# A change to a kernel

A Trainium2 kernel in raw Bass. Each change is traced through the code before it is run; then its result is given, and at the end why.

## The inputs

From the reference program:

~~~python
D_MODEL = 1024
BATCH = 1
SEQ = 1024
DEPTH = 2
DEC_BATCH = 1
DEC_SEQ = 64
PAST_LEN = 256
CHUNK = 64
HEAD_DIM = 64
ROPE_THETA = 10000.0
LN_EPS = 1e-5
D_FF = 4 * D_MODEL
A_WIDTH = D_MODEL // 2
A_GROUPS = 8
A_GROUP_DIM = A_WIDTH // A_GROUPS
A_CHUNK = 128
B_HEADS = (D_MODEL // 2) // HEAD_DIM
B_KV_HEADS = 2
B_GROUP = B_HEADS // B_KV_HEADS
B_WINDOW = 128
B_WIN_CHUNKS = B_WINDOW // CHUNK
C_HEADS = D_MODEL // HEAD_DIM
C_KV_HEADS = 4
C_GROUP = C_HEADS // C_KV_HEADS
IDX_HEADS = 4
IDX_DIM = 64
TOPK_MAX = 256
ATTN_QBLOCK = 128
N_EVEN = (DEPTH + 1) // 2
N_ODD = DEPTH // 2
ALPHA = (2.0 * DEPTH) ** 0.25
BETA = (8.0 * DEPTH) ** -0.25
B_Q = B_HEADS * HEAD_DIM
B_KV = B_KV_HEADS * HEAD_DIM
AB_IN = 2 * A_WIDTH + B_Q + 2 * B_KV
AB_OUT = A_WIDTH + B_Q
AB_SPLITS = (A_WIDTH, 2 * A_WIDTH, 2 * A_WIDTH + B_Q, 2 * A_WIDTH + B_Q + B_KV)
C_Q = C_HEADS * HEAD_DIM
C_KV = C_KV_HEADS * HEAD_DIM
C_QI = IDX_HEADS * IDX_DIM
C_OUT = C_Q
_drawn_inputs = setup_inputs
def setup_inputs(seed: int = 0) -> dict:
    key = jax.random.key(seed)
    ks = jax.random.split(key, 24)
    nrm = lambda k, shape, scale: jax.random.normal(k, shape, jnp.float32) * scale
    b_cache = min(B_WINDOW, PAST_LEN)
    return {
        "x_prompt": nrm(ks[0], (BATCH, SEQ, D_MODEL), 1.0),
        "x_sample": nrm(ks[1], (DEC_BATCH, DEC_SEQ, D_MODEL), 1.0),
        "cache_b_k": nrm(ks[2], (N_EVEN, DEC_BATCH, b_cache, B_KV_HEADS, HEAD_DIM), 1.0),
        "cache_b_v": nrm(ks[3], (N_EVEN, DEC_BATCH, b_cache, B_KV_HEADS, HEAD_DIM), 1.0),
        "cache_c_k": nrm(ks[4], (N_ODD, DEC_BATCH, PAST_LEN, C_KV_HEADS, HEAD_DIM), 1.0),
        "cache_c_v": nrm(ks[5], (N_ODD, DEC_BATCH, PAST_LEN, C_KV_HEADS, HEAD_DIM), 1.0),
        "cache_c_idx": nrm(ks[6], (N_ODD, DEC_BATCH, PAST_LEN, IDX_DIM), 1.0),
        "ab_w_in": nrm(ks[7], (N_EVEN, D_MODEL, AB_IN), D_MODEL ** -0.5),
        "a_ln_g": 1.0 + nrm(ks[8], (N_EVEN, A_WIDTH), 0.01),
        "a_ln_b": nrm(ks[9], (N_EVEN, A_WIDTH), 0.01),
        "a_ws": nrm(ks[10], (N_EVEN, A_GROUPS, A_CHUNK, A_CHUNK), A_CHUNK ** -0.5),
        "a_bs": 1.0 + nrm(ks[11], (N_EVEN, A_GROUPS, A_CHUNK), 0.01),
        "b_sinks": nrm(ks[12], (N_EVEN, B_HEADS), 0.5),
        "ab_w_out": nrm(ks[13], (N_EVEN, AB_OUT, D_MODEL), BETA * AB_OUT ** -0.5),
        "c_w_in": nrm(ks[14], (N_ODD, D_MODEL, C_IN), D_MODEL ** -0.5),
        "c_w_out": nrm(ks[15], (N_ODD, C_OUT, D_MODEL), BETA * C_OUT ** -0.5),
        "ln1_g": 1.0 + nrm(ks[16], (DEPTH, D_MODEL), 0.01),
        "ln1_b": nrm(ks[17], (DEPTH, D_MODEL), 0.01),
        "ln2_g": 1.0 + nrm(ks[18], (DEPTH, D_MODEL), 0.01),
        "ln2_b": nrm(ks[19], (DEPTH, D_MODEL), 0.01),
        "ff_w1": nrm(ks[20], (DEPTH, D_MODEL, D_FF), D_MODEL ** -0.5),
        "ff_w2": nrm(ks[21], (DEPTH, D_FF, D_MODEL), BETA * D_FF ** -0.5),
    }
def setup_inputs(seed=0):
    import zlib
    import numpy as np
    out = dict(_drawn_inputs(seed))
    spreads = {}
    factors = {'a_ln_g': 5.936,
     'a_ln_b': 5.743,
     'a_bs': 8.0,
     'b_sinks': 8.0,
     'ln1_g': 3.422,
     'ln1_b': 3.203,
     'ln2_g': 3.463,
     'ln2_b': 3.395,
     'cache_c_v': 2.927}
    for name, (base, spread) in spreads.items():
        noise = np.random.default_rng([zlib.crc32(name.encode()), seed]).standard_normal(out[name].shape)
        drawn = base * np.exp(spread * noise) if base else spread * noise
        out[name] = __import__('jax').numpy.asarray(drawn.astype(out[name].dtype))
    for name, factor in factors.items():
        out[name] = (out[name] * factor).astype(out[name].dtype)
    return out
~~~

## The kernel

This version passes the check below. Parts that the changes do not touch are left out, as marked.

~~~python
from contextlib import ExitStack
from functools import partial
import numpy as np
import concourse.bass as bass
from concourse import mybir
ALU = mybir.AluOpType
ACT = mybir.ActivationFunctionType
F32 = mybir.dt.float32
F32R = mybir.dt.float32r
I32 = mybir.dt.int32
P = 128
D = 1024
KT = D // P
SEQ = 1024
DEC = 64
# ... lines 16 to 18 left out
SAMPLE = NP_TILES
# ... lines 20 to 35 left out
C_HEADS = 16
C_KV = 4
IDX_HEADS = 4
C_Q = C_HEADS * HD
C_KVW = C_KV * HD
C_QI = IDX_HEADS * HD
C_IN = C_Q + 2 * C_KVW + C_QI + HD + IDX_HEADS
TOPK = 256
TOPK_SAMPLE = min(TOPK, (PAST + DEC) // 4)
COLS = 512
QUARTER = KT // 4
W_SLOTS = 5
FC = 256
N_FC = D_FF // FC
FT = FC // P
MASKED = -1e30
BARRED = -3.0e38
TAKEN = -3.3e38
LARGE = 3.0e38
LEAST_NORMAL = 2.0 ** -126
IDX_COL = C_Q + 2 * C_KVW
IDX_W = C_QI + HD + IDX_HEADS
C_ORDER = [0, 1, SAMPLE, 7, 6, 5, 4, 3, 2]
UNRANKED = 2
C_RANKED = C_ORDER[UNRANKED:]
KEY_SLOTS = NT + 2
OWN = NT + 1
def rows(t):
    return P if t < SAMPLE else DEC
def nkeys(t):
    return (t + 1) * P if t < SAMPLE else PAST + DEC
def key0(t):
# ... lines 68 to 74 stand in the diff
IDX_WIDTH = [max(nkeys(t) for t in C_RANKED[n::RING]) for n in range(RING)]
rows_of_slot = lambda sl: DEC if sl == OWN else P
LAST_TWO = [[t] for t in range(NT - 2)] + [range(NT - 2, NT)]
KEY_QUADS = [range(s0, min(s0 + 4, KEY_SLOTS)) for s0 in range(0, KEY_SLOTS, 4)]
def tok(t):
    return t * P, t * P + rows(t)
RANGES = [(0, 384), (384, 768), (768, TOK)]
class Room:
    def __init__(self, nc, tag, at, end=None):
        self.nc, self.tag, self.at, self.end = nc, tag, at, end or nc.sbuf_usable_end
    def take(self, name, shape, dtype=F32):
        size = 4 * int(np.prod(shape[1:]))
        line = 128 if size >= 512 else 32
        self.at = -(-self.at // line) * line
        x = self.nc.alloc_sbuf_tensor_at(self.tag + name, shape, dtype, offset=self.at)
        self.at += -(-size // 32) * 32
        assert self.at <= self.end, (self.tag, name, self.at - self.end)
        return x
    def from_here(self, tag):
        return Room(self.nc, tag, self.at, self.end)
def encoder(nc, aps):
    with ExitStack() as ctx:
        base = Room(nc, "", -(-nc.sbuf_base // 128) * 128)
        act_at = base.at
        A = base.take("act", [P, NT, D])
        ident = base.take("ident", [P, P])
        ident_r = base.take("ident_r", [P, P], F32R)
        ps = ctx.enter_context(nc.psum_tensor("psum", [P, 8, COLS], F32))
        x2_stored, y_stored = [ctx.enter_context(nc.semaphore(n)) for n in ("x2_stored", "y_stored")]
        x2_dram = nc.dram_tensor("x2_scratch", (TOK, D), F32, kind="Internal").ap()
        aps = dict(aps, x2=x2_dram)
        keep_b = base.from_here("b_")
        va = keep_b.take("va", [P, NT, A_WIDTH])
        kb = keep_b.take("k", [P, NT + 1, P])
        vb = keep_b.take("v", [P, NT + 1, P])
        keep_c = base.from_here("c_")
        kc = keep_c.take("k", [P, NT + 2, C_KVW])
        vc = keep_c.take("v", [P, NT + 2, C_KVW])
        ki = keep_c.take("k_idx", [P, NT + 2, 2 * HD])
        qi = keep_c.take("q_idx", [P, NT, C_QI])
        wi = keep_c.take("w_idx", [P, NT, IDX_HEADS])
        split = Room(nc, "", max(keep_b.at, keep_c.at))
        mhalf = split.take("minus_half", [P, 1])
        halves_at = split.at
        wide = split.from_here("layer_")
# ... lines 120 to 127 stand in the diff
        piece = 4 * QUARTER * COLS
        early_c = EarlyPieces(nc, ctx, "c_in_", [base.at + n * 4 * QUARTER * IDX_W for n in range(3)],
                              aps["c_w_in"], IDX_COL, IDX_W)
        early_0 = EarlyPieces(nc, ctx, "out0_", [w1_at + n * piece for n in range(4)], aps["ab_w_out"], 0, COLS)
        early_1 = EarlyPieces(nc, ctx, "out1_", [top_at - 2 * piece, top_at - piece, top_at], aps["c_w_out"], 0, COLS)
        block_ab_in(nc, aps, split.from_here("ab_in_"), keep_b.from_here("ab_in_"), A, xt, va, kb, vb, ident, ident_r, mhalf, ps)
        block_ab_mixer(nc, aps, split.from_here("ab_mix_"), A, va, kb, vb, ident, early_0, ps)
        block_layer(nc, aps, base.from_here("layer0_"), wide.from_here("layer0w_"), 0, aps["x"], aps["ab_w_out"], A,
# ... lines 136 to 142 stand in the diff
class Split:
    def __init__(self, room, columns):
        self.hi = room.take("xt_hi", [P, KT, columns], F32R)
        self.lo = room.take("xt_lo", [P, KT, TOK + DEC], F32R)
    def high(self, ks, t):
        a, b = tok(t)
        return self.hi[:, ks, a:b] if t < SAMPLE else self.lo[:, ks, TOK:TOK + DEC]
    def low(self, ks, t):
        a, b = tok(t)
        return self.lo[:, ks, a:b]
    def sample(self, k):
        return self.lo[:, k, SEQ:TOK + DEC]
class EarlyPieces:
    def __init__(self, nc, ctx, tag, places, w, c0, width):
        self.arrived = ctx.enter_context(nc.semaphore(tag + "early_arrived"))
        self.pieces = [nc.alloc_sbuf_tensor_at(tag + f"w_early{n}", [P, QUARTER, width], F32, offset=at)
                       for n, at in enumerate(places)]
        self.w, self.columns = w.rearrange("(k p) n -> p k n", p=P), slice(c0, c0 + width)
    def load(self, eng, n):
        eng.dma_start(self.pieces[n][:], self.w[:, QUARTER * n:QUARTER * (n + 1), self.columns]).then_inc(self.arrived, 16)
class Stream:
    def __init__(self, nc, c, tag, room, w, chunks, done, early=(), early_arrived=None):
        self.early, self.early_arrived = early, early_arrived
        self.n_early = len(early)
        self.w = w.rearrange("(k p) n -> p k n", p=P)
        self.chunks = chunks
        self.n = 4 * len(chunks)
        self.raw = room.take("w_raw", [P, 2, QUARTER, COLS], F32)
        self.hi = room.take("w_hi", [P, W_SLOTS, QUARTER, COLS], F32R)
        self.lo = room.take("w_lo", [P, W_SLOTS, QUARTER, COLS], F32R)
        self.arrived = [c(nc.semaphore(tag + f"w_arrived{i}")) for i in range(2)]
        self.hi_made = c(nc.semaphore(tag + "w_hi_made"))
# ... lines 175 to 180 left out
    def load(self, eng, n):
        if n < self.n_early:
            return
        j, q = divmod(n, 4)
        c0, w = self.chunks[j]
        if n >= self.n_early + 2:
            eng.wait_ge(self.lo_made, n - 1)
        eng.dma_start(self.raw_piece(n), self.w[:, QUARTER * q:QUARTER * q + QUARTER, c0:c0 + w]).then_inc(
            self.arrived[(n - self.n_early) % 2], 16)
# ... lines 190 to 255 left out
class Norm:
# ... lines 257 to 271 left out
    def load(self, eng):
        eng.dma_start(self.g[:], self.g_row.to_broadcast([P, self.width])).then_inc(self.loaded, 16)
        eng.dma_start(self.b[:], self.b_row.to_broadcast([P, self.width])).then_inc(self.loaded, 16)
# ... lines 275 to 320 left out
def block_ab_in(nc, aps, room, x_room, A, xt, va, kb, vb, ident, ident_r, mhalf, ps):
    tag = "ab_in_"
    banks = [ps[:, i] for i in range(8)]
    with ExitStack() as s:
# ... lines 325 to 352 left out
        def _(sp):
# ... lines 354 to 364 left out
            for n in (2, 3):
                st.load(sp, n)
            for t in range(2, NT):
                load_x(t)
            st.load(sp, 4)
            ln.load(sp)
            sp.dma_start(table[:, 0:NP_TILES], aps["rope"][0:SEQ].rearrange("(t p) c -> p t c", p=P)).then_inc(table_arrived, 16)
            sp.dma_start(table[0:DEC, SAMPLE], aps["rope"][SEQ:TOK]).then_inc(table_arrived, 16)
            for n in range(5, st.n):
                st.load(sp, n)
# ... lines 375 to 498 left out
def block_ab_mixer(nc, aps, room, A, va, kb, vb, ident, early, ps):
# ... lines 500 to 503 left out
    with ExitStack() as s:
        c = s.enter_context
        sb = lambda name, shape: room.take(name, shape)
# ... lines 507 to 514 left out
        S = sb("scores", [P, B_HEADS, 2 * P])
# ... lines 516 to 534 left out
        nkeys = lambda t: P if t == 0 else (2 * P if t < SAMPLE else P + DEC)
# ... lines 536 to 538 left out
        def kT_keys(t, half):
            flat = kT[half * HD:half * HD + HD].rearrange("p s k -> p (s k)")
            s0 = first_slot(t) * P
            return flat[:, s0:s0 + nkeys(t)]
        @block.sync
        def _(sp):
# ... lines 545 to 554 left out
            for n in range(len(early.pieces)):
                early.load(sp, n)
# ... lines 557 to 563 left out
        def _(act):
# ... lines 565 to 574 left out
            def softmax(t):
                r, nk = rows(t), nkeys(t)
# ... lines 577 to 607 left out
        def _(dve):
# ... lines 609 to 629 left out
            def scores(t):
                r, nk = rows(t), nkeys(t)
# ... lines 632 to 665 left out
        def _(pe):
# ... lines 667 to 694 left out
            def scores(t):
                r, nk = rows(t), nkeys(t)
# ... lines 697 to 746 left out
        self.A, self.hi, self.lo, self.ident, self.bank_of = A, hi, lo, ident, bank_of
# ... lines 748 to 767 left out
def block_layer(nc, aps, room, w_room, layer, resid, w_out, A, xw, xt, ident, mhalf, stored, early, ps, next_early=None):
    w1 = aps["ff_w1"][layer].rearrange("(k p) (n f) -> p k n f", p=P, f=FC)
    w2 = aps["ff_w2"][layer].rearrange("(n f p) d -> p n f d", p=P, f=FT)
    NR = len(RANGES)
    G1 = FT * NR
# ... lines 773 to 793 left out
    with ExitStack() as s:
        c = s.enter_context
        sb = lambda name, shape, dt=F32: room.take(name, shape, dt)
# ... lines 797 to 802 left out
        top = Room(nc, tag, w1_at)
        assert w_room.at <= top.at
        w1_hi, w1_lo = [top.take(n, [P, KT, FC], F32R) for n in ("w1_hi", "w1_lo")]
# ... lines 806 to 839 left out
        def _(sp):
# ... lines 841 to 847 left out
            for n in range(W_SLOTS + 2):
                st.load(sp, n)
                if n == 1:
                    ln1.load(sp)
# ... lines 852 to 857 left out
            for n in range(W_SLOTS + 2, st.n):
                st.load(sp, n)
# ... lines 860 to 862 left out
            ln2.load(sp)
# ... lines 864 to 866 left out
            if next_early is not None:
                sp.wait_ge(w1_lo_made, FT * N_FC)
                for n in range(len(next_early.pieces)):
                    next_early.load(sp, n)
# ... lines 871 to 891 left out
        def w1_high(act, i, f, wait):
            if f == 0:
                act.wait_ge(w1_in, 16 * i + 16)
            if wait:
                act.wait_ge(h_done, G1 * i - G1 + NR * (f + 1))
# ... lines 897 to 905 left out
        def w2_high_last(act, f):
            if f == 0:
                act.wait_ge(w2_in, 16 * N_FC)
            act.wait_ge(h_done, G1 * LAST + NR * (f + 1))
            act.copy(w2_place(w1_hi, f), w2_part(f)).then_inc(w2_hi_made, 1)
        def h_high(act, i, buf, f, settled=True):
            for n in range(NR):
                g = NR * f + n
# ... lines 914 to 993 left out
        def h_low(dve, i, buf, f):
            for n in range(NR):
                g = NR * f + n
# ... lines 997 to 1090 left out
        def first_group(pe, i, g):
            f, n = divmod(g, NR)
# ... lines 1093 to 1106 left out
        def second_product(pe, i, buf, prior, last=False):
            pe.wait_ge(w2_lo_made, i + 1)
            pe.wait_ge(h_lo_made, G1 * i + G1)
            for g in range(G2):
# ... lines 1111 to 1119 left out
                parts = [(buf, f, w2_hi[:, f, d], w2_lo[:, f, d]) for f in range(FT)]
                if last:
                    k = slice(j * COLS // P, (j + 1) * COLS // P)
                    parts += [(1 - buf, f, w2_place(w1_hi, f)[:, k], w2_place(w1_lo, f)[:, k]) for f in range(FT)]
                for n, (hb, f, high, low) in enumerate(parts):
# ... lines 1125 to 1127 left out
                    end = n == len(parts) - 1
# ... lines 1129 to 1151 left out
        def _(pe):
# ... lines 1153 to 1172 left out
            for n in range(NR):
# ... lines 1174 to 1178 left out
            for g in range(NR, G1):
# ... lines 1180 to 1203 left out
class Ranking:
    def __init__(self, nc, c, tag, first, idx, top8, wi, rel, where):
        self.first, self.idx, self.top8, self.wi, self.rel, self.where = first, idx, top8, wi, rel, where
# ... lines 1207 to 1213 left out
    def scored(self, m):
        w, nk = IDX_WIDTH[m % RING], nkeys(C_RANKED[m])
        return self.idx[m % RING][0:rows(C_RANKED[m]), w - nk:w]
    def relu(self, act, m, i):
        t, y = C_RANKED[m], self.count(m, i)
        r, nk = rows(t), nkeys(t)
# ... lines 1220 to 1228 left out
    def mix(self, dve, m, i):
        t, y, out = C_RANKED[m], self.count(m, i), self.scored(m)
        r, nk = rows(t), nkeys(t)
        dve.wait_ge(self.relu_done, y + 1)
        src, w = self.rel[0:r, i % 2, 0:nk], self.wi[0:r, t, i:i + 1]
# ... lines 1234 to 1242 left out
    def prompts(self, m):
        return sum(t < SAMPLE for t in C_RANKED[self.first:m + 1])
    def eight(self, m):
        return self.top8[0:rows(C_RANKED[m]), m % RING]
    def find(self, dve, ranks):
        for m in ranks:
            if m in self.last:
                dve.wait_ge(self.chain, self.last[m])
            elif C_RANKED[m] < SAMPLE:
# ... lines 1252 to 1257 left out
    def take(self, dve, ranks):
        self.find(dve, ranks)
        self.mark(dve, ranks)
# ... lines 1261 to 1263 left out
    def product(self, pe, out, q, m, ki_hh, ki_ll):
        t = C_RANKED[m]
        k0, nk = key0(t), nkeys(t)
# ... lines 1267 to 1272 left out
class Bisect:
    def __init__(self, nc, c, tag, room, scored, bits):
        self.scored, self.bits = scored, bits
# ... lines 1276 to 1280 left out
    def signs(self, act, i, k, junk):
        m = BISECTED[i]
        bias = 0.0 if k == 0 else self.bits[:, i:i + 1].bitcast(F32)
        if k >= 1:
            act.wait_ge(self.moved[i], k)
        act.activation(junk[:, 0:nkeys(C_RANKED[m])], self.scored(m), ACT.Sign, bias=bias, scale=-1.0,
                       accum_out=self.sums[:, i:i + 1]).then_inc(self.summed[i], 1)
    def move(self, dve, i, k):
        above = nkeys(C_RANKED[BISECTED[i]]) - 2 * TOPK
        bits, flip, bit = self.bits[:, i:i + 1], self.flip[:, i:i + 1], STEPS - 1 - k
# ... lines 1291 to 1294 left out
        if k == 0:
            ins = dve.tensor_scalar(bits, flip, 1 << (bit - 1), None, ALU.bitwise_xor)
        elif bit > 0:
            ins = dve.scalar_tensor_tensor(out=bits, in0=flip, scalar=1 << (bit - 1), in1=bits,
                                           op0=ALU.bitwise_xor, op1=ALU.bitwise_xor)
        else:
            ins = dve.tensor_tensor(bits, flip, bits, ALU.bitwise_xor)
        ins.then_inc(self.moved[i], 1)
class Cut:
    def __init__(self, nc, c, tag, sb, scored, bits):
        n = len(BISECTED)
        self.scored, self.bits = scored, bits
# ... lines 1307 to 1315 left out
    def settle(self, dve, junk):
        for i, m in enumerate(BISECTED):
            nk = nkeys(C_RANKED[m])
            ins = dve.tensor_scalar(junk[:, i, 0:nk], self.scored(m), self.bits[:, i:i + 1].bitcast(F32), None,
# ... lines 1320 to 1322 left out
        self.link(dve, dve.tensor_scalar(self.step[:], self.bits[:], 31, 1, ALU.arith_shift_right, ALU.bitwise_or))
        self.link(dve, dve.tensor_tensor(self.step[:], self.step[:], self.up[:], ALU.bitwise_and))
        self.link(dve, dve.tensor_tensor(self.bits[:], self.bits[:], self.step[:], ALU.add))
        self.link(dve, dve.tensor_scalar(self.up[:], self.bits[:], 0x7FFFFFFF, None, ALU.bitwise_and))
        self.link(dve, dve.tensor_scalar(self.normal[:], self.up[:].bitcast(F32), LEAST_NORMAL, None, ALU.is_ge))
        self.link(dve, dve.tensor_tensor(self.cut[:], self.bits[:].bitcast(F32), self.normal[:], ALU.mult))
    MASK_STEPS = 7
    def mask(self, dve, i, step, equal, counted):
        m = BISECTED[i]
        nk, scored, cut = nkeys(C_RANKED[m]), self.scored(m), self.cut[:, i:i + 1]
# ... lines 1333 to 1357 left out
def block_c_in(nc, aps, room, scratch, A, xt, kc, vc, ki, qi, wi, idx, top8, bits, ident_r, x2_stored, early, ps):
# ... lines 1359 to 1363 left out
    with ExitStack() as s:
# ... lines 1365 to 1375 left out
        qi_tok = scratch.take("q_idx_split", [P, SCORED_EARLY, IDX_HEADS, 2, HD], F32R)
        qiS = scratch.take("q_idx_stacked", [P, SCORED_EARLY, IDX_HEADS, P], F32R)
        item_out = lambda m, i: ps[0:rows(C_RANKED[m]), item_banks(m, i)[0]:item_banks(m, i)[-1] + 1].rearrange(
            "p b c -> p (b c)")[:, 0:nkeys(C_RANKED[m])]
        ranking = Ranking(nc, c, tag, 0, idx, top8, wi, rel, item_out)
        bisect = Bisect(nc, c, tag, room, ranking.scored, bits)
# ... lines 1382 to 1403 left out
        def _(sp):
            for n in range(W_SLOTS + 2):
                st.load(sp, n)
# ... lines 1407 to 1409 left out
            sp.dma_start(kc[:, CACHE], tiles(aps["cache_c_k"])).then_inc(loaded, 16)
            sp.dma_start(vc[:, CACHE], tiles(aps["cache_c_v"])).then_inc(loaded, 16)
            for h in range(2):
                sp.dma_start(ki[:, CACHE, h * HD:(h + 1) * HD], tiles(aps["cache_c_idx"])).then_inc(loaded, 16)
            for n in range(W_SLOTS + 2, st.n):
                st.load(sp, n)
            sp.wait_ge(read, 2 * NT)
            sp.dma_start(tiles(aps["p_c_k"]), kc[:, 0:NP_TILES]).then_inc(stored, 16)
            sp.dma_start(tiles(aps["p_c_v"]), vc[:, 0:NP_TILES]).then_inc(stored, 16)
            sp.dma_start(tiles(aps["p_c_idx"]), ki[:, 0:NP_TILES, 0:HD]).then_inc(stored, 16)
            sp.dma_start(aps["s_c_k"], kc[0:DEC, OWN]).then_inc(stored, 16)
            sp.dma_start(aps["s_c_v"], vc[0:DEC, OWN]).then_inc(stored, 16)
            sp.dma_start(aps["s_c_idx"], ki[0:DEC, OWN, 0:HD]).then_inc(stored, 16)
# ... lines 1423 to 1426 left out
        def _(pool):
            for sem_range in finished:
                pool.sem_clear(sem_range)
            for m in range(SCORED_EARLY):
                r = rows(C_RANKED[m])
                pool.wait_ge(qi_hi_made, m + 1)
                pool.tensor_tensor(qi_tok[0:r, m, :, 1], heads_of(qi[:, C_RANKED[m]], r), qi_tok[0:r, m, :, 0],
                                   ALU.subtract).then_inc(qi_lo_made, 1)
        @block.scalar
        def _(act):
# ... lines 1437 to 1443 left out
            for part, r in KEY_PARTS:
                act.copy(ih[0:r, part], ki[0:r, part]).then_inc(ih_made, 1)
            for m in range(SCORED_EARLY):
                r = rows(C_RANKED[m])
                act.copy(qi_tok[0:r, m, :, 0], heads_of(qi[:, C_RANKED[m]], r)).then_inc(qi_hi_made, 1)
# ... lines 1449 to 1451 left out
            for m in range(SCORED_EARLY):
                r = rows(C_RANKED[m])
# ... lines 1454 to 1465 left out
            act.wait_ge(ranking.relu_done, SCORED_EARLY * IDX_HEADS)
# ... lines 1467 to 1473 left out
        def _(dve):
# ... lines 1475 to 1482 left out
            for j in range(len(chunks)):
                for t in range(NT):
# ... lines 1485 to 1501 left out
                    if j == 0:
                        n = IDX_HEADS + 1
                        rope(dve, link, bank[:, 0:n * HD].rearrange("p (h d) -> p h d", d=HD), table[0:r, t], turn, n)
                        dve.tensor_tensor(qi[0:r, t].rearrange("p (h d) -> p h d", d=HD), turn[:, 0, 0:IDX_HEADS],
                                          turn[:, 1, 0:IDX_HEADS], ALU.add)
                        twice = lambda i: turn[:, i, IDX_HEADS:IDX_HEADS + 1].to_broadcast([r, 2, HD])
                        dve.tensor_tensor(ki[0:r, slot].rearrange("p (h d) -> p h d", d=HD), twice(0), twice(1), ALU.add)
                        dve.tensor_copy(wi[0:r, t], bank[:, n * HD:IDX_W]).then_inc(read, 1)
                    elif j >= 2:
                        if g == 2 * NT:
                            dve.wait_ge(ranking.mixed, SCORED_EARLY * IDX_HEADS)
# ... lines 1513 to 1515 left out
                    else:
                        rope(dve, link, bank[:, 0:C_KVW].rearrange("p (h d) -> p h d", d=HD), table[0:r, t], turn, C_KV)
                        dve.tensor_tensor(kc[0:r, slot].rearrange("p (h d) -> p h d", d=HD), turn[:, 0, 0:C_KV],
                                          turn[:, 1, 0:C_KV], ALU.add)
                        dve.tensor_copy(vc[0:r, slot], bank[:, C_KVW:2 * C_KVW]).then_inc(read, 1)
                    if j == 1:
                        if t == 0:
                            for n, (part, kr) in enumerate(KEY_PARTS):
                                dve.wait_ge(ih_made, n + 1)
                                dve.tensor_tensor(il[0:kr, part], ki[0:kr, part], ih[0:kr, part], ALU.subtract).then_inc(il_made, 1)
# ... lines 1526 to 1541 left out
        def _(pe):
            turn = lambda bank, at, src: pe.transpose(bank[:, at:at + src.shape[0]].bitcast(F32R), src,
                                                      ident_r[0:src.shape[0], 0:src.shape[0]])
            def turn_queries(m):
                r = rows(C_RANKED[m])
# ... lines 1547 to 1550 left out
            def beside(t):
# ... lines 1552 to 1564 left out
                    turn_queries(0)
                if t == 3:
                    pe.wait_ge(lo_copied, len(KEY_QUADS))
                    turn_queries(1)
                    turn_queries(2)
                if t == 4:
                    pe.wait_ge(q_copied, SCORED_EARLY)
                for m, i in ITEMS_AT.get(t, []):
                    y = ranking.count(m, i)
                    if m >= 1:
                        pe.wait_ge(ranking.relu_done, max(y - 1, IDX_HEADS))
                    ranking.product(pe, [banks[b] for b in item_banks(m, i)], qiS[:, m, i, 0:rows(C_RANKED[m])], m,
                                    ki_hh, ki_ll)
            for j in range(len(chunks)):
                def ready(t):
                    g = j * NT + t
                    if g >= 4:
                        pe.wait_ge(read, g - 3)
                for tiles in LAST_TWO if j < len(chunks) - 1 else [[t] for t in range(NT)]:
                    halfway = partial(beside, tiles[0]) if j == 1 and len(tiles) == 2 else None
                    st.product(pe, [(t, banks[(j * NT + t) % 4]) for t in tiles], j, xt, ready, halfway)
                    if j == 1:
                        beside(tiles[-1])
def block_c_mixer(nc, room, A, kc, vc, ki, qi, wi, idx, top8, bits, ident, ident_r, next_early, ps):
    tag = "c_mix_"
    NS, HP = KEY_SLOTS, C_HEADS
    ORDER, RANKED, FIRST = C_ORDER, C_RANKED, UNRANKED
    NR = len(RANKED)
    slot0 = lambda t: 0 if t < SAMPLE else NP_TILES
    blocks = lambda t: -(-nkeys(t) // P)
    width = lambda t, b: min(P, nkeys(t) - b * P)
    groups = lambda t: -(-blocks(t) // 4)
# ... lines 1597 to 1603 stand in the diff
            mixes_at[begin[m] + x_mix].append((m, i))
# ... lines 1605 to 1612 stand in the diff
    tile_of = lambda use: ORDER[use[1] // HP] if use[0] == "head" else RANKED[use[1]]
    uses = []
    for x in range(HP * NT):
        uses += [("head", x)] + [("item",) + item for item in items_at[x]]
    place, before, owner, at = {}, {}, {}, 0
    for use in uses:
        n = -(-nkeys(tile_of(use)) // COLS)
        at += at % n
        place[use] = [(at + b) % 4 for b in range(n)]
        before[use] = sorted({owner[b] for b in place[use] if b in owner})
        owner.update({b: use for b in place[use]})
        at += n
    def deep(x):
        return all(len(place[("head", z)]) == 1 for z in range(max(x, 0), x + 3)) if x + 2 < HP * NT else False
    QUERY_AT = [10, 11, 12, 13]
    IDX_SLOTS = max(blocks(t) for t in RANKED[SCORED_EARLY:])
    UNITS = [("k", [0]), ("k", [1]), ("idx", [0, 1, 2, 3]), ("idx", list(range(4, IDX_SLOTS)))]
    UNITS += [("k", [sl]) for sl in (NP_TILES, NP_TILES + 1, OWN, 2, 3, 4, 5, 6, 7)]
    unit_at = {x: 1 + n for n, x in enumerate([2, 4, 6, 15, 18, 21, 24, 31, 33, 35, 37, 40])}
    assert len(unit_at) + 1 == len(UNITS)
    CUT_AT = 1
    with ExitStack() as s:
        c = s.enter_context
        sb = lambda name, shape, dt=F32: room.take(name, shape, dt)
        sem = lambda name: c(nc.semaphore(tag + name))
        k_hh = sb("k_hi_hi", [P, C_KV, NS * P], F32R)
        k_ll = sb("k_lo_lo", [P, C_KV, NS * P], F32R)
        ki_hh = sb("k_idx_hi_hi", [P, IDX_SLOTS * P], F32R)
        ki_ll = sb("k_idx_lo_lo", [P, IDX_SLOTS * P], F32R)
        q_tok = sb("q_split", [P, HP, 2, HD], F32R)
        qS = sb("q_stacked", [P, 2, HP, P], F32R)
        counts = Room(nc, tag, room.at - 4 * HP * P).take("cut_counts", [P, 2, SEQ])
        qi_tok = sb("q_idx_split", [P, 2, IDX_HEADS, 2, HD], F32R)
        qiS = sb("q_idx_stacked", [P, IDX_HEADS, P], F32R)
        early = sb("early_mask", [P, 2 * P])
        nm = sb("minus_max", [P, 2, HP])
        rs = sb("row_sum", [P, 2, HP])
        rden = sb("rden", [P, 2, HP])
        rel = sb("relu", [P, 2, max(nkeys(t) for t in RANKED[SCORED_EARLY:])])
        wide_at = room.at
        S = sb("scores", [P, 2, SEQ])
        E = sb("probs", [P, 2, SEQ])
        pT = sb("probs_T", [P, 2, 8, P])
        assert max(nkeys(t) for t in ORDER[0:3]) <= SEQ - COLS - P
        KRING = 3
        spare = lambda n, name: Room(nc, tag, wide_at + 4 * (SEQ * n + SEQ - COLS)).take(name, [P, COLS], F32R)
        kh = [spare(n, f"k_split_hi{n}") for n in range(KRING)]
        kl = [spare(KRING + n, f"k_split_lo{n}") for n in range(KRING)]
        kh_made, kl_made = sem("k_hi_made"), sem("k_lo_made")
        q_hi_made, q_lo_made = sem("q_hi_made"), sem("q_lo_made")
        qi_hi_made, qi_lo_made = sem("q_idx_hi_made"), sem("q_idx_lo_made")
        masks = sem("masks_made")
        turned, copied = sem("transposed"), sem("transposes_copied")
        s_done, s_read, e_done = sem("scores_done"), sem("scores_read"), sem("probs_ready")
        o_done, o_read, rden_made = sem("outputs_done"), sem("outputs_read"), sem("rden_made")
        banks = [ps[:, i] for i in range(8)]
        srows = rows_of_slot
        wide = lambda use, r, n: ps[0:r, place[use][0]:place[use][-1] + 1].rearrange("p b c -> p (b c)")[:, 0:n]
        ranking = Ranking(nc, c, tag, SCORED_EARLY, idx, top8, wi, rel,
                          lambda m, i: wide(("item", m, i), rows(RANKED[m]), nkeys(RANKED[m])))
        heads_of = lambda x, r: x[0:r].rearrange("p (h d) -> p h d", d=HD)
        quads = lambda bank, r: bank.rearrange("p (b q) -> p b q", q=P)[:, :, 0:r]
        cuts = Cut(nc, c, tag, sb, ranking.scored, bits)
        def unit_parts(u, split):
            kind, slots = UNITS[u]
            r, w = srows(slots[0]), COLS if kind == "k" else len(slots) * P
            part = split[u % KRING][0:r, 0:w]
            if kind == "k":
                return (part.rearrange("p (h two d) -> p h two d", h=C_KV, two=2),
                        heads_of(kc[:, slots[0]], r).unsqueeze(2).to_broadcast([r, C_KV, 2, HD]))
            return part, ki[:, slots[0]:slots[-1] + 1].rearrange("p s c -> p (s c)")
# ... lines 1684 to 1692 stand in the diff
            pool.memset(early[:], 0.0).then_inc(masks, 1)
            pool.wait_ge(masks, 1)
            pool.memset(early[0:CHUNK, 3 * CHUNK:], MASKED).then_inc(masks, 1)
            def q_idx_low(m):
                r = rows(RANKED[m])
                pool.wait_ge(qi_hi_made, m - SCORED_EARLY + 1)
                pool.tensor_tensor(qi_tok[0:r, m % 2, :, 1], heads_of(qi[:, RANKED[m]], r), qi_tok[0:r, m % 2, :, 0],
                                   ALU.subtract).then_inc(qi_lo_made, 1)
            def q_low(p):
                r = rows(ORDER[p])
                pool.wait_ge(q_hi_made, p + 1)
                pool.tensor_tensor(q_tok[0:r, :, 1], heads_of(A[:, ORDER[p]], r), q_tok[0:r, :, 0],
                                   ALU.subtract).then_inc(q_lo_made, 1)
            def k_low(u):
                pool.wait_ge(kh_made, u + 1)
                high, src = unit_parts(u, kh)
                low, _ = unit_parts(u, kl)
                pool.tensor_tensor(low, src, high, ALU.subtract).then_inc(kl_made, 1)
            k_low(0)
            q_low(0)
            k_low(1)
            for x in range(HP * (NT - 1)):
# ... lines 1715 to 1722 stand in the diff
                    k_low(unit_at[x] + 1)
        @block.scalar
        def _(act):
            n = [0]
            def copy(out, bank):
                act.wait_ge(turned, n[0] + 1)
                act.copy(out, bank).then_inc(copied, 1)
                n[0] += 1
            def q_idx_high(m):
                r = rows(RANKED[m])
                if m >= SCORED_EARLY + 2:
                    act.wait_ge(ranking.i_done, IDX_HEADS * (m - 1 - SCORED_EARLY))
                act.copy(qi_tok[0:r, m % 2, :, 0], heads_of(qi[:, RANKED[m]], r)).then_inc(qi_hi_made, 1)
            def q_high(p):
                r = rows(ORDER[p])
                if p >= 1:
                    act.wait_ge(s_done, HP * (p - 1) + 1)
                act.copy(q_tok[0:r, :, 0], heads_of(A[:, ORDER[p]], r)).then_inc(q_hi_made, 1)
            def idx_queries(m):
                r = rows(RANKED[m])
                if m > SCORED_EARLY:
                    act.wait_ge(ranking.i_done, IDX_HEADS * (m - SCORED_EARLY))
                copy(qiS[:, :, 0:r], quads(banks[4 + n[0] % 2], r))
            def k_high(u):
                high, src = unit_parts(u, kh)
                act.copy(high, src).then_inc(kh_made, 1)
            def unit(u):
                kind, slots = UNITS[u]
                r, k0 = srows(slots[0]), slots[0] * P
                for keys, idx_keys in ((k_hh, ki_hh), (k_ll, ki_ll)):
                    bank = banks[4 + n[0] % 2]
                    if kind == "k":
# ... lines 1755 to 1757 left out
            def queries(p, g):
# ... lines 1759 to 1761 left out
                if p >= 2 and g == 0:
                    act.wait_ge(s_done, HP * (p - 1))
                copy(qS[:, p % 2, 4 * g:4 * g + 4, 0:r], quads(banks[4 + n[0] % 2], r))
            def exp(x):
                p, h = divmod(x, HP)
                r, nk = rows(ORDER[p]), nkeys(ORDER[p])
# ... lines 1768 to 1770 left out
            def copy_probs(x):
                t = ORDER[x // HP]
                r = rows(t)
                if x >= 2:
                    act.wait_ge(o_done, x - 1)
                for g in range(groups(t)):
                    nb = min(4, blocks(t) - 4 * g)
                    bank = quads(banks[4 + n[0] % 2], r)
                    last = width(t, 4 * g + nb - 1)
                    if last == P:
                        copy(pT[:, x % 2, 4 * g:4 * g + nb, 0:r], bank[:, 0:nb])
                    else:
                        act.wait_ge(turned, n[0] + 1)
                        act.copy(pT[:, x % 2, 4 * g:4 * g + nb - 1, 0:r], bank[:, 0:nb - 1])
                        copy(pT[0:last, x % 2, 4 * g + nb - 1, 0:r], bank[0:last, nb - 1])
            k_high(0)
            q_high(0)
            k_high(1)
            unit(0)
            for g in range(4):
                queries(0, g)
            def next_exp(x):
                if x + 1 < HP * NT:
                    exp(x + 1)
                    for m, i in items_at[x + 1]:
                        ranking.relu(act, m, i)
            for x in range(-1, HP * NT):
                p, h = divmod(x, HP)
                if deep(x):
                    next_exp(x)
                if x >= 0:
                    copy_probs(x)
# ... lines 1803 to 1816 stand in the diff
                        unit(unit_at[x])
                        if unit_at[x] + 1 < len(UNITS):
                            k_high(unit_at[x] + 1)
                if not deep(x):
                    next_exp(x)
        @block.vector
        def _(dve):
            def scores(x):
                p, h = divmod(x, HP)
                t = ORDER[p]
                r, nk = rows(t), nkeys(t)
                mask = ranking.scored(p - FIRST) if p >= FIRST else early[0:r, 2 * P - nk:2 * P]
                if h == 0 and p - FIRST in BISECTED:
                    dve.wait_ge(cuts.masked, BISECTED.index(p - FIRST) + 1)
                elif h == 0 and p > FIRST:
                    dve.wait_ge(ranking.chain, ranking.last[p - FIRST])
                dve.wait_ge(s_done, x + 1)
                if x >= 2:
                    dve.wait_ge(e_done, x - 1)
                dve.tensor_tensor_reduce(S[0:r, x % 2, 0:nk], wide(("head", x), r, nk), mask, -HD ** -0.5, LARGE,
                                         ALU.add, ALU.min, nm[0:r, p % 2, h:h + 1]).then_inc(s_read, 1)
            def outputs(p, b):
                t, r = ORDER[p], rows(ORDER[p])
                dve.wait_ge(e_done, HP * p + 8 * b + 8)
                if p >= 2:
                    dve.wait_ge(o_read, 2 * (p - 2) + b + 1)
                dve.reciprocal(rden[0:r, p % 2, 8 * b:8 * b + 8], rs[0:r, p % 2, 8 * b:8 * b + 8]).then_inc(rden_made, 1)
                dve.wait_ge(rden_made, 2 * p + b + 1)
                dve.wait_ge(o_done, HP * p + 8 * b + 8)
                dve.tensor_tensor(A[0:r, t, b * COLS:(b + 1) * COLS].rearrange("p (h d) -> p h d", d=HD),
                                  heads_of(banks[6 + b], r), rden[0:r, p % 2, 8 * b:8 * b + 8].unsqueeze(2).to_broadcast([r, 8, HD]),
                                  ALU.mult).then_inc(o_read, 1)
            cuts.settle(dve, counts)
            dve.wait_ge(masks, 2)
            for x in range(HP * NT):
                p, h = divmod(x, HP)
# ... lines 1853 to 1864 left out
                for m, i in mixes_at[x]:
                    if i == 0 and m > SCORED_EARLY:
                        dve.wait_ge(s_read, begin[m])
# ... lines 1868 to 1877 left out
                if h == HP - 1 and SCORED_EARLY <= p - 1 and p < NT - 1:
# ... lines 1879 to 1881 left out
        def _(pe):
# ... lines 1883 to 1913 left out
            def idx_queries(m):
                r = rows(RANKED[m])
                pe.wait_ge(qi_lo_made, m - SCORED_EARLY + 1)
                group([(h * P, flat(qi_tok[0:r, m % 2, h]), r) for h in range(IDX_HEADS)], ident_r)
                idx_group[m] = n[0]
# ... lines 1919 to 1923 left out
            def scores(x):
                p, h = divmod(x, HP)
                t = ORDER[p]
                r, nk, k0 = rows(t), nkeys(t), key0(t)
# ... lines 1928 to 1939 left out
            def transposes(x):
                t = ORDER[x // HP]
# ... lines 1942 to 1944 left out
                    group([(b % 4 * P, E[0:r, x % 2, b * P:b * P + width(t, b)], r)
                           for b in range(4 * g, min(4 * g + 4, blocks(t)))], ident)
            def values(x, at):
                p, h = divmod(x, HP)
                t = ORDER[p]
                r = rows(t)
                kv, b = h // (C_HEADS // C_KV), h // 8
                pe.wait_ge(copied, at)
                if h % 8 == 0 and p >= 1:
                    pe.wait_ge(o_read, 2 * p + b - 1)
                o = h % 8 * HD
                for kb in range(blocks(t)):
                    w = width(t, kb)
                    mm = pe.matmul(banks[6 + b][0:r, o:o + HD], pT[0:w, x % 2, kb, 0:r],
                                   vc[0:w, slot0(t) + kb, kv * HD:(kv + 1) * HD], start=(kb == 0), stop=(kb == blocks(t) - 1))
                mm.then_inc(o_done, 1)
            unit(0)
            unit_groups[0] = n[0]
            for g in range(4):
                queries(0, g)
            query_groups[0] = n[0]
            ready = {}
            issued = 0
            for x in range(-1, HP * NT):
                p, h = divmod(x, HP)
                while issued < HP * NT and issued <= x + (2 if deep(x) else 1):
                    scores(issued)
                    for m, i in items_at[issued]:
                        item(m, i)
                    issued += 1
                if x >= 0:
                    transposes(x)
# ... lines 1977 to 1984 stand in the diff
                    if x in unit_at:
                        unit(unit_at[x])
                        unit_groups[unit_at[x]] = n[0]
                    if x >= 1:
                        values(x - 1, ready[x - 1])
            values(HP * NT - 1, ready[HP * NT - 1])
def rope_table():
    inv = np.exp(-np.float32(np.log(THETA)) * np.arange(HALF, dtype=np.float32) / np.float32(HALF)).astype(np.float32)
    pos = np.concatenate([np.arange(SEQ), PAST + np.arange(DEC)]).astype(np.float32)
    ang = (pos[:, None] * inv[None, :]).astype(np.float32)
    cos, sin = np.cos(ang), np.sin(ang)
    return np.concatenate([cos, cos, -sin, sin], axis=1).astype(np.float32)
OUTPUTS = [
    ("y_prompt", (SEQ, D), (1, SEQ, D)),
    ("y_sample", (DEC, D), (1, DEC, D)),
    ("p_b_k", (B_WIN, B_KV * HD), (1, 1, B_WIN, B_KV, HD)),
    ("p_b_v", (B_WIN, B_KV * HD), (1, 1, B_WIN, B_KV, HD)),
    ("p_c_k", (SEQ, C_KVW), (1, 1, SEQ, C_KV, HD)),
    ("p_c_v", (SEQ, C_KVW), (1, 1, SEQ, C_KV, HD)),
    ("p_c_idx", (SEQ, HD), (1, 1, SEQ, HD)),
    ("s_a_v", (DEC, A_WIDTH), (1, 1, DEC, A_WIDTH)),
    ("s_b_k", (DEC, B_KV * HD), (1, 1, DEC, B_KV, HD)),
    ("s_b_v", (DEC, B_KV * HD), (1, 1, DEC, B_KV, HD)),
    ("s_c_k", (DEC, C_KVW), (1, 1, DEC, C_KV, HD)),
    ("s_c_v", (DEC, C_KVW), (1, 1, DEC, C_KV, HD)),
    ("s_c_idx", (DEC, HD), (1, 1, DEC, HD)),
]
def kernel(x_prompt, x_sample, cache_b_k, cache_b_v, cache_c_k, cache_c_v, cache_c_idx,
           ab_w_in, a_ln_g, a_ln_b, a_ws, a_bs, b_sinks, ab_w_out, c_w_in, c_w_out,
           ln1_g, ln1_b, ln2_g, ln2_b, ff_w1, ff_w2):
    import concourse.bacc as bacc
# ... lines 2016 to 2039 left out
    ins = {k: np.ascontiguousarray(v) for k, v in ins.items()}
    nc = bacc.Bacc("TRN2", target_bir_lowering=False, num_devices=1)
    aps, arrays = {}, {}
    for k, v in ins.items():
# ... lines 2044 to 2050 left out
~~~

## The check

Each version is built for the chip and then run in the instruction-level simulator with its race detector on. The run must end, and the outputs must be finite and agree with the reference within bounds. A version can fail by a data race, a semaphore race, a deadlock, NaN or inf, wrong values, a read of memory that it has not written, or a refusal by the build. The simulator fills memory that was never written with NaN and refuses most reads of bytes that still belong to an earlier tile.

## Change 1, to the kernel above

~~~diff
--- before.py
+++ after.py
@@ -68,7 +68,7 @@
     return 0 if t < SAMPLE else NP_TILES * P
 def rounds(m):
     return (TOPK if C_RANKED[m] < SAMPLE else TOPK_SAMPLE) // 8
-RING = 4
+RING = 5
 SCORED_EARLY = 3
 BISECTED = [1, 2]
 STEPS = 32
@@ -120,8 +120,8 @@
         xt, xw = Split(split, SEQ), Split(wide, TOK)
         top_at = (nc.sbuf_usable_end - 4 * (sum(IDX_WIDTH) + 8 * RING + 2 * 8)) // 128 * 128
         top = Room(nc, "c_", top_at)
-        rank0_at = top_at + 4 * (IDX_WIDTH[RING - 1] + IDX_WIDTH[0] - nkeys(C_RANKED[0]))
-        idx = {n: top.take(f"idx_scores{n}", [P, IDX_WIDTH[n]]) for n in [RING - 1, *range(RING - 1)]}
+        rank0_at = top_at + 4 * (sum(IDX_WIDTH[SCORED_EARLY:]) + IDX_WIDTH[0] - nkeys(C_RANKED[0]))
+        idx = {n: top.take(f"idx_scores{n}", [P, IDX_WIDTH[n]]) for n in [*range(SCORED_EARLY, RING), *range(SCORED_EARLY)]}
         top8 = top.take("top8", [P, RING, 8])
         bits = top.take("threshold_bits", [P, len(BISECTED)], I32)
         w1_at = (split.end - 2 * 4 * KT * FC) // 128 * 128
@@ -136,7 +136,7 @@
                     xw, xt, ident, mhalf, x2_stored, early_0, ps, early_c)
         block_c_in(nc, aps, Room(nc, "c_in_", split.at, rank0_at), Room(nc, "c_in_scratch_", act_at, act_at + 4 * NT * D),
                    A, xt, kc, vc, ki, qi, wi, idx, top8, bits, ident_r, x2_stored, early_c, ps)
-        block_c_mixer(nc, Room(nc, "c_mix_", halves_at, top_at - 2 * piece), A, kc, vc, ki, qi, wi, idx, top8, bits,
+        block_c_mixer(nc, Room(nc, "c_mix_", halves_at, top_at - piece), A, kc, vc, ki, qi, wi, idx, top8, bits,
                       ident, ident_r, early_1, ps)
         block_layer(nc, aps, base.from_here("layer1_"), wide.from_here("layer1w_"), 1, aps["x2"], aps["c_w_out"], A,
                     xw, xt, ident, mhalf, y_stored, early_1, ps)
@@ -1597,7 +1597,7 @@
     items_at = [[] for _ in range(HP * NT)]
     mixes_at = [[] for _ in range(HP * NT)]
     rounds_at = [[] for _ in range(HP * NT)]
-    begin = {m: 12 if m == SCORED_EARLY else HP * (m - 1) for m in range(SCORED_EARLY, NR)}
+    begin = {m: 12 if m == SCORED_EARLY else HP * (m - 2) for m in range(SCORED_EARLY, NR)}
     for m in range(SCORED_EARLY, NR):
         for i, (x_item, x_mix) in enumerate([(-2, 0), (-1, 1), (2, 3), (3, 4)]):
             items_at[begin[m] + x_item].append((m, i))
@@ -1605,8 +1605,8 @@
     def spread(m, count, lo, hi):
         for j in range(count):
             rounds_at[lo + j * (hi - lo) // count].append(m)
-    for m, parts in {3: [(13, 18, 48), (11, 48, 64), (8, 64, 80)], 4: [(5, 53, 64), (12, 64, 80), (15, 80, 96)],
-                     5: [(4, 69, 80), (11, 80, 96), (17, 96, 112)], 6: [(2, 85, 96), (10, 96, 112), (20, 112, 128)]}.items():
+    for m, parts in {3: [(17, 18, 48), (9, 48, 64), (6, 64, 80)], 4: [(3, 38, 48), (11, 48, 64), (9, 64, 80), (9, 80, 96)],
+                     5: [(6, 64, 80), (10, 80, 96), (16, 96, 112)], 6: [(2, 80, 96), (5, 96, 112), (25, 112, 128)]}.items():
         assert sum(count for count, _, _ in parts) == rounds(m)
         for count, lo, hi in parts:
             spread(m, count, lo, hi)
@@ -1684,9 +1684,9 @@
         block = c(nc.Block())
         @block.sync
         def _(sp):
-            next_early.load(sp, 0)
             next_early.load(sp, 1)
             sp.wait_ge(s_read, HP * (4 + FIRST + 1))
+            next_early.load(sp, 0)
             next_early.load(sp, 2)
         @block.gpsimd
         def _(pool):
@@ -1715,8 +1715,8 @@
                 p, h = divmod(x, HP)
                 if x == 1:
                     q_idx_low(SCORED_EARLY)
-                if h == 2 and SCORED_EARLY < p + 2 < NR:
-                    q_idx_low(p + 2)
+                if h == 2 and SCORED_EARLY < p + 3 < NR:
+                    q_idx_low(p + 3)
                 if h == 5:
                     q_low(p + 1)
                 if x in unit_at and unit_at[x] + 1 < len(UNITS):
@@ -1803,14 +1803,14 @@
                     if x == 1:
                         q_idx_high(SCORED_EARLY)
                     if p + 1 < NT:
-                        if h == 2 and SCORED_EARLY < p + 2 < NR:
-                            q_idx_high(p + 2)
+                        if h == 2 and SCORED_EARLY < p + 3 < NR:
+                            q_idx_high(p + 3)
                         if h == 5:
                             q_high(p + 1)
                         if x == 7:
                             idx_queries(SCORED_EARLY)
-                        if h == 7 and SCORED_EARLY < p + 2 < NR:
-                            idx_queries(p + 2)
+                        if h == 7 and SCORED_EARLY < p + 3 < NR:
+                            idx_queries(p + 3)
                         if h in QUERY_AT:
                             queries(p + 1, QUERY_AT.index(h))
                     if x in unit_at:
@@ -1977,8 +1977,8 @@
                     ready[x] = n[0]
                     if x == 7:
                         idx_queries(SCORED_EARLY)
-                    if h == 7 and SCORED_EARLY < p + 2 < NR:
-                        idx_queries(p + 2)
+                    if h == 7 and SCORED_EARLY < p + 3 < NR:
+                        idx_queries(p + 3)
                     if h in QUERY_AT and p + 1 < NT:
                         queries(p + 1, QUERY_AT.index(h))
                         query_groups[p + 1] = n[0]
~~~

### Trace

1. Diff in order.
- `RING` 4→5: sets `IDX_WIDTH`, `idx`, `top8` and slot `m % RING`.
- `rank0_at` and the `idx` order become slots 3,4,0,1,2.
- The `block_c_mixer` room end goes from `top_at - 2 * piece` to `top_at - piece`.
- `begin` becomes 16(m-2) for m≥4. The rounds are spread anew.
- SP: early piece 0 is loaded after `s_read` 112 instead of at once.
- Pool, ACT, PE: index queries of rank p+3 instead of p+2 (`qi_tok`, `qiS`, banks 4/5).

2. Ranks m=0..6 are tiles 8,7,6,5,4,3,2, with keys 320,1024,896,768,640,512,384. `IDX_WIDTH` is now 512,1024,896,768,640, sum 3840 (was 3328). Bytes taken: 15360+160 (`top8`)+32 (`bits`)=15552, against the reserved 4·(3840+40+16)=15584. That fits.

3. `rank0_at` = top+4·(768+640+512-320)=top+6400. For a 128-multiple end, top drops from end-13568 to end-15616, i.e. by 2048. The old value was top_old+4352, so the absolute address is unchanged. `block_c_in` scores only m=0,1,2; m=0 writes columns 192:512 of slot 0, starting exactly at `rank0_at`. Slots 3 and 4 lie under the c_in room, but are first written in the mixer.

4. Slot reuse. m=5 takes slot 0 from m=0, whose mask is read by heads 32..47. `dve.wait_ge(s_read, begin[m])` waits for 48. m=6 takes slot 1 from m=1, read through head 63, and waits for 64. m=3 and m=4 own their slots. `top8` follows the same modulus.

5. Rounds: 17+9+6, 3+11+9+9, 6+10+16, 2+5+25 are all 32. Mixes end at x=16,36,52,68; rounds start at 18,38,64,80. They end before 80,96,112,128, the first heads reading each mask (16·(m+2)). The finishing step at h=15 of p=m+1 still fits. At most two rounds of one rank fall in one x (25 over 16), as 20 over 16 did before.

6. Index queries. p+3 gives m=4,5,6 at p=1,2,3. `q_idx_high` at x=18,34,50: m=5 waits `i_done` 4 (m=3, items at 10,11,14,15), m=6 waits 8 (m=4, items 30,31,34,35). `idx_queries` at x=23,39,55 need `i_done` 4,8,12; the last m=5 item is at 51. The first items of m=4,5,6 are at 30,46,62, issued at PE x≥28,44,61, after the groups at 23,39,55. PE and ACT order the bank-4/5 groups alike: transposes, index queries, queries, unit. Index key units 2 and 3 run at x=4 and 6, before any item.

7. Could the item move deadlock the score banks? Two-bank items of m=4 now sit where `deep` holds and PE runs two heads ahead. By the `place` loop: h10 at=10, m=3 items on banks 0,1; 0,1; 2,3; 2,3; h16 at=28. Then h30 at=42, residue 2 as for h10, so m=4 repeats m=3's pattern exactly. At PE x=32, item (4,2) takes banks 2,3 from h32 and h33, so DVE must read h33 before PE issues `values(31)`.

8. Would `outputs(1, 1)`, which waits `o_done` 32, block DVE before score 33? Its call site is in left-out lines. The same demand exists at PE x=8: item (3,0) takes banks 0,1 from h8 and h9, so h9 must be read before `values(7)`, which `outputs(0, 0)` awaits. The offset is equal, one head past the half; with both halves called alike, no cycle arises. The printed lines show none.

9. ACT side: `relu(4,0)` runs in ACT x=29 before `copy_probs(29)`, since `deep(29)` holds; item (4,1) gets its banks. `relu(4,2)` needs mix (4,0) at DVE x=32, whose `s_read` 32 is already met. m=5: h46 bank 2, item 3, h47 bank 0, item 1, h48 banks 2,3: all owners are read by then. Item (5,2) at PE 49 needs h49 read, which needs only `e_done` 48. m=6 is one bank as well. No cycle.

10. Piece 0 overlapping live mixer tiles? With B the aligned base: `halves_at`=B+75456; `k_hh` and `k_ll` reach 120576, index keys 126720, `q_tok` 134912, `qS` 151296, `qi_tok` 155392, `qiS` 157440, `early` 158464, three statistics 158848, `rel` 164992, S 173184, E 181376, pT 189568 (all +B), then small cut tiles. With end 212992, top is 197376 and piece 0 is [189184,193280). It does overlap the tail of pT and the cut tiles.

11. What is live there after `s_read` 112? Head 111 (tile 4, five blocks) still copies and reads pT[:,1,4] afterwards. That block ends 1536 bytes before pT's end. Piece 0 reaches only B+384 bytes into pT (for that end). `assert w_room.at <= top.at` bounds B: wide Splits end at B+147200, a Stream of 49152 there ends at B+196352, against `w1_at`=end-16384=196608. So B≤256, and the overlap is ≤640 bytes, blocks 6 and 7. For another end the same bound on end-B gives the same 640. That the Stream sits in `w_room` is in left-out lines; the other room could not hold it below the Splits.

12. Blocks 6 and 7 last serve tiles 7 and 6 (p=3,4). Their `values` precede score 111 on PE, and the Trainium skill's TensorE page states matmuls complete in program order; `s_read` follows `s_done`. Cut tiles end their work before p=4's masks. `kl[2]` in pT's tail ends by x=40.

13. Pieces 1 and 2. Piece 1 is [193280,197376), above the mixer room end and below `idx`, so its immediate load is clean. Piece 2 covers slot 3 (3072 bytes) and 1024 bytes of slot 4, last read by heads of p=5 and p=6, i.e. up to 111: `s_read` 112 closes it.

14. Layer 1: `w_lo` slots 3 and 4 are [188160,192256) and [192256,196352) at B=0. Piece 0 touches slots 3,4 and piece 1 slot 4; slot 2 is clear even at B=256. Slots 3,4 are filled from pieces 3,4, after pieces 0,1 are split. Pieces 1 and 2 met `w1_hi` before too. The load order 1,0,2 shares one semaphore; two unordered DMAs already shared it, so consumers could not rely on order.

15. The riskiest new access is the piece 0 load onto pT's tail; `sp.wait_ge(s_read, HP * (4 + FIRST + 1))` plus the five-block width of tile 4 closes it. The hidden `outputs` placement leaves some deadlock risk. No fault was found; a pass is forecast.

Verdict before the run: it passes the check (chance of passing: 82 in 100).

### Result

The version passed the check.

## Why change 1 passed

A near version failed with a data race:

~~~text
RaceCondition: Single-core race (core 0)
WRITE(out1_w_early2_80) without proper synchronization with prior op WRITE(c_idx_scores0_66) which is DVE instruction #1867, but this WRITE is only synchronized with DVE instructions through #1866. The current op is SDMA packets on HWDGE queue of SP (qSPDynamicHW) engines 0,1,2,3,4,5,6,7,8,9,10,11,12,13,14,15 (#140 on engine 0).
Prior Instruction I-10931 : DVE MatchReplace wait:S[c_mix_ranking_steps]>=207 out=[dt.float32@c_idx_scores0_66_set:[[512, 128], [1, 512]]] in=[dt.float32@c_top8_69_set:[[40, 128], [1, 8]], dt.float32@c_idx_scores0_66_set:[[512, 128], [1, 512]]] imm_value=-3.3e+38  update:S[c_mix_ranking_steps]++1
[cut]
~~~

From that version to this one:

~~~diff
--- before.py
+++ after.py
@@ -119,8 +119,8 @@
         wide = split.from_here("layer_")
         xt, xw = Split(split, SEQ), Split(wide, TOK)
-        top_at = (nc.sbuf_usable_end - 4 * (sum(IDX_WIDTH[0:RING - 1]) + 8 * RING + 2 * 8)) // 128 * 128
+        top_at = (nc.sbuf_usable_end - 4 * (sum(IDX_WIDTH) + 8 * RING + 2 * 8)) // 128 * 128
         top = Room(nc, "c_", top_at)
-        rank0_at = top_at + 4 * (IDX_WIDTH[RING - 2] + IDX_WIDTH[0] - nkeys(C_RANKED[0]))
-        idx = {n: top.take(f"idx_scores{n}", [P, IDX_WIDTH[n]]) for n in [RING - 2, *range(RING - 2)]}
+        rank0_at = top_at + 4 * (sum(IDX_WIDTH[SCORED_EARLY:]) + IDX_WIDTH[0] - nkeys(C_RANKED[0]))
+        idx = {n: top.take(f"idx_scores{n}", [P, IDX_WIDTH[n]]) for n in [*range(SCORED_EARLY, RING), *range(SCORED_EARLY)]}
         top8 = top.take("top8", [P, RING, 8])
         bits = top.take("threshold_bits", [P, len(BISECTED)], I32)
@@ -1674,5 +1674,4 @@
         quads = lambda bank, r: bank.rearrange("p (b q) -> p b q", q=P)[:, :, 0:r]
         cuts = Cut(nc, c, tag, sb, ranking.scored, bits)
-        idx[RING - 1] = sb(f"idx_scores{RING - 1}", [P, IDX_WIDTH[RING - 1]])
         def unit_parts(u, split):
             kind, slots = UNITS[u]
~~~

The place most easily broken is early piece 2. It is 4096 bytes at `top_at`, loaded after `sp.wait_ge(s_read, HP * (4 + FIRST + 1))`, which is 112. By the code, that wait covers masks read by heads up to 111, so ranks up to m=4 only.

`[*range(SCORED_EARLY, RING), *range(SCORED_EARLY)]` puts slots 3 and 4 first. Piece 2 then covers all 3072 bytes of slot 3 (m=3, heads 80 to 95) and 1024 bytes of slot 4 (m=4, heads 96 to 111).

The near version kept slot 4 in the mixer room and ordered the top 3, 0, 1, 2. Piece 2 therefore took the first 1024 bytes of slot 0, where m=5 lives with `RING = 5`. Its last sixteen rounds run over x=96 to 111 and heads 112 to 127 read it. The message names this pair: `WRITE(out1_w_early2_80)` against a DVE MatchReplace on `c_idx_scores0_66`, 512 wide, as tile 3's keys are, and synchronised only through DVE #1866, one instruction short.

Before the change, slot 0 also lay under piece 2. With `RING = 4` its last tenant was m=4, so the same wait was enough. Such an overwrite would spoil rank 5's mask on a chip too (not run).

The trace in hindsight. The forecast was right. Step 13 decided it: piece 2 covers slot 3 and 1024 bytes of slot 4, whose last reader is head 111. Step 15 names piece 0 over pT's tail as riskiest, while the near run shows piece 2 against the slot order; step 13 had already closed that one. Left-out lines carry part of step 8 (where `outputs` is called), step 11 (which room holds the Stream), step 12 (the cut's ordering) and step 14 (which pieces fill which slots). The pass settles for the simulator the bank-deadlock doubt of steps 7 to 9 and the overlap doubt of steps 10 to 12 and 14.

To carry over. When a ring of buffers is resized or reordered beneath an early DMA load, list which slots the load's bytes cover and which rank is the last tenant of each under the new modulus, then compare that rank's last reader with the semaphore value the load waits for.
